# A change to a kernel

A Trainium2 kernel in raw Bass. Each change is traced through the code before it is run; then its result is given, and at the end why.

## The inputs

From the reference program:

~~~python
D_MODEL = 1024
BATCH = 1
SEQ = 256
DEPTH = 1
HEAD_DIM = 64
N_Q_HEADS = 8
N_KV_HEADS = 2
Q_GROUP = N_Q_HEADS // N_KV_HEADS
Q_WIDTH = N_Q_HEADS * HEAD_DIM
KV_WIDTH = N_KV_HEADS * HEAD_DIM
AXIS_DIM = HEAD_DIM // 2
ROPE_THETA = 10000.0
Q_BLOCK = 128
GRID_W = 64
LRU_WIDTH = D_MODEL
LRU_BLOCKS = 16
LRU_BLOCK_W = LRU_WIDTH // LRU_BLOCKS
CONV_WIDTH = 4
CONV_PAD = (1, 2)
RG_C = 8.0
N_BRANCHES = 2
IN_WIDTH = Q_WIDTH + 2 * KV_WIDTH + 2 * LRU_WIDTH + N_BRANCHES * D_MODEL
SPLITS = (Q_WIDTH, Q_WIDTH + KV_WIDTH, Q_WIDTH + 2 * KV_WIDTH,
          Q_WIDTH + 2 * KV_WIDTH + LRU_WIDTH, Q_WIDTH + 2 * KV_WIDTH + 2 * LRU_WIDTH)
N_EXPERTS = 32
TOP_K = 4
D_FF = D_MODEL
SWIGLU_LIMIT = 7.0
SWIGLU_ALPHA = 1.702
DISPATCH_BLOCK = 256
NORM_EPS = 1e-6
kernel_name = 'hybrid_gqa_rglru_moe_encoder'
_drawn_inputs = setup_inputs
def setup_inputs(seed: int = 0) -> dict:
    key = jax.random.key(seed)
    ks = jax.random.split(key, 24)
    f32 = jnp.float32
    nrm = lambda k, shape, fan_in: jax.random.normal(k, shape, f32) * (fan_in ** -0.5)
    small = lambda k, shape: 0.01 * jax.random.normal(k, shape, f32)
    gain = lambda k, shape: 1.0 + 0.05 * jax.random.normal(k, shape, f32)
    u = jax.random.uniform(ks[13], (DEPTH, 2, LRU_WIDTH), f32, 0.9, 0.999)
    s = u ** (1.0 / RG_C)
    lru_lambda = jnp.log(s) - jnp.log1p(-s)
    return {
        'x': jax.random.normal(ks[0], (BATCH, SEQ, D_MODEL), f32),
        'norm1_g': gain(ks[1], (DEPTH, D_MODEL)),
        'w_in': nrm(ks[2], (DEPTH, D_MODEL, IN_WIDTH), D_MODEL),
        'b_in': small(ks[3], (DEPTH, IN_WIDTH)),
        'q_norm_g': gain(ks[4], (DEPTH, HEAD_DIM)),
        'k_norm_g': gain(ks[5], (DEPTH, HEAD_DIM)),
        'conv_w': nrm(ks[6], (DEPTH, CONV_WIDTH, LRU_WIDTH), CONV_WIDTH),
        'conv_b': small(ks[7], (DEPTH, LRU_WIDTH)),
        'lru_wa': nrm(ks[8], (DEPTH, 2, LRU_BLOCKS, LRU_BLOCK_W, LRU_BLOCK_W), LRU_BLOCK_W),
        'lru_ba': small(ks[9], (DEPTH, 2, LRU_BLOCKS, LRU_BLOCK_W)),
        'lru_wi': nrm(ks[10], (DEPTH, 2, LRU_BLOCKS, LRU_BLOCK_W, LRU_BLOCK_W), LRU_BLOCK_W),
        'lru_bi': small(ks[11], (DEPTH, 2, LRU_BLOCKS, LRU_BLOCK_W)),
        'lru_lambda': lru_lambda,
        'w_attn_o': nrm(ks[14], (DEPTH, Q_WIDTH, D_MODEL), Q_WIDTH),
        'w_lru_o': nrm(ks[15], (DEPTH, LRU_WIDTH, D_MODEL), LRU_WIDTH),
        'w_out': nrm(ks[16], (DEPTH, D_MODEL, D_MODEL), D_MODEL),
        'norm2_g': gain(ks[17], (DEPTH, D_MODEL)),
        'w_router': nrm(ks[18], (DEPTH, D_MODEL, N_EXPERTS), D_MODEL),
        'b_router': small(ks[19], (DEPTH, N_EXPERTS)),
        'w_gu': nrm(ks[20], (DEPTH, N_EXPERTS, D_MODEL, 2 * D_FF), D_MODEL),
        'b_gu': small(ks[21], (DEPTH, N_EXPERTS, 2 * D_FF)),
        'w_down': nrm(ks[22], (DEPTH, N_EXPERTS, D_FF, D_MODEL), D_FF),
        'b_down': small(ks[23], (DEPTH, N_EXPERTS, D_MODEL)),
        'final_g': gain(ks[12], (D_MODEL,)),
    }
def setup_inputs(seed=0):
    import zlib
    import numpy as np
    out = dict(_drawn_inputs(seed))
    spreads = {}
    factors = {'q_norm_g': 3.595,
     'k_norm_g': 3.316,
     'lru_ba': 22.193,
     'lru_bi': 13.862,
     'b_gu': 8.0,
     'b_down': 8.0}
    for name, (base, spread) in spreads.items():
        noise = np.random.default_rng([zlib.crc32(name.encode()), seed]).standard_normal(out[name].shape)
        drawn = base * np.exp(spread * noise) if base else spread * noise
        out[name] = __import__('jax').numpy.asarray(drawn.astype(out[name].dtype))
    for name, factor in factors.items():
        out[name] = (out[name] * factor).astype(out[name].dtype)
    return out
~~~

## The kernel

This version passes the check below. Parts that the changes do not touch are left out, as marked.

~~~python
import numpy as np
import concourse.bass as bass
from concourse import mybir
from contextlib import ExitStack
P = 128
D = 1024
TOK = 256
T = TOK // P
KD = D // P
HD = 64
NQ, NKV = 8, 2
NH = NQ + NKV
QW, KVW = NQ * HD, NKV * HD
QKV = QW + 2 * KVW
GRID_W = 64
THETA = 10000.0
EPS = 1e-6
RG_C = 8.0
TAPS, PAD_L, PAD_R = 4, 1, 2
NE, TOPK = 32, 4
# ... lines 21 to 23 left out
CH = 4096
# ... lines 25 to 33 left out
C_G1, C_G2, C_BIN, C_CW, C_CB, C_LB, C_LAM, C_COS, C_SIN, C_BGU, C_WR = (
    0, 8, 16, 48, 80, 88, 120, 136, 264, 392, 904)
C_ALL = C_WR + KD * NE
def encoder_layer(nc, x, consts, squares, rows, pre, w_lru, w_gu, w_down, b_down, out):
    f32, f32r, bf16, i32, u32 = (mybir.dt.float32, mybir.dt.float32r, mybir.dt.bfloat16, mybir.dt.int32,
                                 mybir.dt.uint32)
    ALU, ACT, AX = mybir.AluOpType, mybir.ActivationFunctionType, mybir.AxisListType
    ctx = ExitStack()
    with ctx:
        def sb(name, shape, dt=f32):
            return ctx.enter_context(nc.sbuf_tensor(name, shape, dt))
        def sem(name):
            return ctx.enter_context(nc.semaphore(name))
# ... lines 47 to 64 left out
        qkv = late[:, KD * TOK:KD * TOK + T * QKV].rearrange("p (t w) -> p t w", t=T)
        attnT = qT
        kT = late[:, KD * TOK + T * QKV:].rearrange("p (a n) -> p a n", a=NKV)
        wrg = sb("wrg", [P, KD, NE])[:, :, :]
        tri = sb("tri", [P, 2, P], bf16)
# ... lines 70 to 76 stand in the diff
        brt = sb("brt", [P, NE])
        small = sb("small", [P, 256])
        ident, upper, ones, slotno = (sq[:, i, :] for i in range(4))
        hb = cst[:, C_BIN + 16:C_BIN + 32]
        gA = hn[:, :, :].rearrange("p t d -> p (t d)").rearrange("p (k n) -> p k n", k=KD)
        col = [0]
        def scratch(n):
            col[0] += n
# ... lines 85 to 91 stand in the diff
        lruR, lruI, lruA, lruE = (lru[:, 2048 * i:2048 * (i + 1)] for i in range(4))
        x2T = lruI.rearrange("p (t k n) -> p t k n", t=T, k=KD)
        rec_hi, rec_lo = kn(lru_r[:, 2048:4096]), kn(wide_r[:, KD * TOK:])
# ... lines 95 to 134 left out
        ps = ctx.enter_context(nc.psum_tensor("ps", [P, 8, BANK], f32))
        def half(bank, h):
            return ps[:, bank, h * TOK:(h + 1) * TOK]
        x_in, cst_in, tables_in, sq_in, bias_in, late_in, out_done_dma = (
            sem(n) for n in ("x_in", "cst_in", "tables_in", "sq_in", "bias_in", "late_in", "out_stored"))
        slot_full = [sem(f"slot_full{i}") for i in range(SLOTS)]
        extra_full = [sem(f"extra_full{i}") for i in range(2)]
        half_full = sem("half_full")
        router_in = sem("router_weights_in")
        lruw_in = sem("lru_weights_in")
        split_hi, split_lo = sem("chunk_high"), sem("chunk_low")
        h_hi, h_lo, rec_split, attn_split = (sem(n) for n in ("h_high", "h_low", "rec_split", "attn_split"))
        chunk_used = [sem(f"chunk_used{j}") for j in range(PER)]
        gu_done, dn_done = chunk_used[3], chunk_used[5]
        v_step, a_step = sem("v_step"), sem("a_step")
        sq_sum, var_inv, rstd_ok, normed = sem("sq_sum"), sem("var_inv"), sem("rstd_ok"), sem("normed")
        tposed, hT_v = sem("tposed"), sem("hT_v")
        group_done, group_read = sem("group_done"), sem("group_read")
        qkv_done, qkv_ok = sem("qkv_done"), sem("qkv_ok")
        conv_ok, conv_half = sem("conv_ok"), sem("conv_half")
        margins = sem("margins")
        gate_ps, gate_read, lru_x, lru_t, lru_w, lru_s, lru_unit = (
# ... lines 157 to 162 stand in the diff
            sem(n) for n in ("score_ps", "max_ok", "exp_ok", "prob_ok", "probT_ps", "probT_ok", "pv_ps", "attn_ok"))
        branch_ps, merged_ok, mixed_ps, x2_ok = sem("branch_ps"), sem("merged_ok"), sem("mixed"), sem("x2_ok")
        logit_ps, top_ok, ex_ok, mask_ok, rank_ps, gateT_ps, cols_ok, passes_ok, tri_ok = (
            sem(n) for n in ("logit_ps", "top_ok", "top_exp_ok", "mask_ok", "rank_ps", "gateT_ps",
                             "cols_ok", "passes_ok", "tri_ok"))
        sel_ok, xg_ps, xg_cp, xT_ps, xg_ok, gu_v, gu_a, tp_ps, tp_read, sgate_ok, sg_ps, sg_ok = (
            sem(n) for n in ("sel_ok", "xg_ps", "xg_copied", "xgT_ps", "xg_ok", "gu_copied_v", "gu_copied_a", "tp_ps",
                             "tp_read", "sel_gate_ok", "sgT_ps", "sgT_ok"))
        g_ok, sig_ok, u_ok, a1_ok, act_ok, out_ok, y_ok = (
            sem(n) for n in ("g_clamped", "sigmoid_ok", "u_clamped", "gated_ok", "act_ok", "out_ok", "y_ok"))
        fin_ok, zeros = sem("fin_ok"), sem("zeros_ok")
        mix_part = sem("mix_part")
        last_in = [sem(f"last_quarter_in{r}") for r in range(8)]
        last_out = sem("last_out_v")
        block = ctx.enter_context(nc.Block())
# ... lines 178 to 190 left out
        def extra_rows(x, r):
            return late[:, r * 2048:(r + 1) * 2048] if x == 0 else (pbuf, xr_flat)[r][:, 0:2048]
        def slot(s):
            return ring[s][:, :] if s < SLOTS - 1 else wide[:, :]
        CONSUMED = ([(group_done, 4), (group_done, 8), (qkv_done, T), (qkv_done, 2 * T)]
# ... lines 196 to 201 stand in the diff
        PLACE = [2 * (c % PAIRS) for c in range(PRE - 2)] + [LOWS, 2]
        def low(c):
            return ring_r[PLACE[c]][:, 0:WIDTH[c]]
# ... lines 205 to 218 left out
        def _(sp):
            for t in range(T):
                sp.dma_start(x_sb[:, t, :], x[t * P:(t + 1) * P, :]).then_inc(x_in, 16)
            def expert_load(k):
# ... lines 223 to 225 left out
                if i >= SLOTS:
                    n0, j0 = step_of(RING_CHUNKS[i - SLOTS])
                    sp.wait_ge(chunk_used[j0], n0 + 1 if j0 < 4 else n0 + AHEAD)
                else:
                    for freed in FREED.get(s, ()):
                        sp.wait_ge(*freed)
                if k == HALF:
                    half_load(slot(s)[:, 0:2048], k, 0, slot_full[s])
                else:
                    sp.dma_start(slot(s), expert_src(n if j < 4 else n - 1, j)).then_inc(slot_full[s], 16)
            def half_load(dst, k, r, full):
                n, j = step_of(k)
                sp.dma_start(dst, expert_src(n, j)[:, r * 2048:(r + 1) * 2048]).then_inc(full, 16)
            for c in range(PRE):
                if c == 13:
# ... lines 241 to 247 stand in the diff
                elif c >= PAIRS:
# ... lines 249 to 256 stand in the diff
                    sp.dma_start(cst[:, C_COS:C_WR], consts[:, C_COS:C_WR]).then_inc(tables_in, 16)
                    for h in range(2):
                        for b in range(2):
                            of, to = slice(64 * h, 64 * h + 64), slice(b, P, 2)
                            sp.dma_start(g2[to, 4 * h:4 * h + 4],
# ... lines 262 to 265 left out
                    sp.dma_start(ring[LOWS][:, KD * TOK:], w_lru[0]).then_inc(lruw_in, 16)
                if c == 6:
                    sp.wait_ge(gate_ps, 16)
                    sp.dma_start(ring[LOWS][:, KD * TOK:], w_lru[1]).then_inc(lruw_in, 16)
# ... lines 270 to 273 left out
            sp.dma_start(late[:, :], expert_src(n, j)).then_inc(extra_full[0], 16)
            for k in (4, 5):
                expert_load(k)
            sp.wait_ge(merged_ok, KD)
# ... lines 278 to 280 left out
            sp.wait_ge(x2_ok, 2 * T)
# ... lines 282 to 298 left out
            for j, (after, used) in enumerate(LAST_AFTER):
                sp.wait_ge(chunk_used[used], sp.snap(n_pass + after))
# ... lines 301 to 303 left out
            for n in range(2 * T):
                t, cols = n // 2, slice((n % 2) * BANK, (n % 2 + 1) * BANK)
                sp.wait_ge(fin_ok, n + 1)
                sp.dma_start(out[t * P:(t + 1) * P, cols], x_sb[:, t, cols]).then_inc(out_done_dma, 16)
            sp.wait_ge(out_done_dma, 16 * 2 * T)
        @block.scalar
        def _(act):
            act.dma_start(sq[:, :, :], squares).then_inc(sq_in, 16)
            act.dma_start(cst[:, 0:C_COS], consts[:, 0:C_COS]).then_inc(cst_in, 16)
            def sum_squares(junk, src, t):
                nc.scalar.activation(junk[:, t, :], src[:, t, :], ACT.Square,
                                     accum_out=ssum[:, t:t + 1]).then_inc(sq_sum, 1)
# ... lines 316 to 319 left out
                act.wait_ge(warm_ok, times)
                nc.scalar.activation(warm, warm, ACT.Sqrt).then_inc(warm_ok, 1)
            def split_high(c, parts=range(2)):
# ... lines 323 to 329 stand in the diff
                                         ACT.Copy).then_inc(split_hi, 1)
            def group(i):
                act.wait_ge(group_done, i + 1 if i < 4 else i // 2 * 2 + 2)
                src = half(4 + i, 0) if i < 4 else half(4 + (i // 2) % 2, i % 2)
                if i < 8:
# ... lines 335 to 337 left out
                    nc.scalar.activation(xr[:, i, PAD_L:PAD_L + TOK], src, ACT.Identity,
                                         bias=cst[:, C_BIN + i:C_BIN + i + 1]).then_inc(group_read, 1)
                elif i < 16:
                    nc.scalar.activation(gelu[:, i - 8, :], src, ACT.Identity,
                                         bias=cst[:, C_BIN + i:C_BIN + i + 1]).then_inc(group_read, 1)
                else:
# ... lines 344 to 346 left out
                    nc.scalar.activation(dst, src, ACT.Tanh, scale=0.5,
                                         bias=hb[:, i - 16:i - 15]).then_inc(group_read, 1)
            def lru_gates(u, blocks):
                if u == 1 and blocks[0] == 0:
                    act.wait_ge(lru_unit, 1)
                for c in blocks:
                    for m in range(4):
# ... lines 354 to 357 left out
                        nc.scalar.activation(dst, half(6 + (n % 4) // 2, n % 2), ACT.Tanh, scale=0.5,
                                             bias=cst[:, b:b + 1]).then_inc(gate_read, 1)
            def lru_decay(u, part):
                blocks = [((4 * d + c) * TOK, 8 * d + 4 * u + c) for d in range(2) for c in range(4)]
                if part == 0:
                    act.wait_ge(gate_read, 16 * (u + 1))
                    act.wait_ge(lam_ok, 1)
                if part == 0:
                    for o, k in blocks:
                        nc.scalar.activation(lruA[:, o:o + TOK], lruR[:, o:o + TOK], ACT.Exp, scale=lam_h[:, k:k + 1],
                                             bias=lam_h[:, k:k + 1]).then_inc(lru_x, 1)
                elif part == 1:
                    act.wait_ge(lru_x, 9 * u + 8)
                    nc.scalar.activation(lruE, lruA, ACT.Square).then_inc(lru_x, 1)
                else:
                    act.wait_ge(lru_x, 9 * (u + 1))
                    for o, k in blocks:
                        nc.scalar.activation(lruR[:, o:o + TOK], lruR[:, o:o + TOK], ACT.Tanh, scale=lam_h[:, k:k + 1],
                                             bias=lam_h[:, k:k + 1]).then_inc(lru_t, 1)
            def lru_root(u):
                act.wait_ge(lru_w, u + 1)
                nc.scalar.activation(lruE, lruE, ACT.Sqrt, scale=-0.25).then_inc(lru_s, 1)
            def copy_qk():
# ... lines 381 to 385 left out
                nc.scalar.activation(kT[:, :, :].rearrange("p a n -> p (a n)"), ps[:, 2, :], ACT.Copy).then_inc(qk_cp, 1)
# ... lines 387 to 394 left out
            nc.scalar.activation(lam_t[1], lam_t[0], ACT.Exp, scale=-1.0).then_inc(lam_e, 1)
# ... lines 396 to 398 left out
            for i in range(4, 8):
                group(i)
                if i == 5:
                    split_high(Q_CHUNK + 1)
            split_high(4)
            lru_gates(0, range(4))
            act.wait_ge(qk_inv, 1)
            nc.scalar.activation(qk_rstd, qk_rstd, ACT.Sqrt).then_inc(qk_rs, 1)
# ... lines 407 to 418 stand in the diff
            split_high(7)
# ... lines 420 to 447 stand in the diff
                    split_high(11)
            load_sqrt_table(2)
            for c in range(12, PRE):
                split_high(c)
            act.wait_ge(out_ok, 1 + AHEAD)
            act.dma_start(bdn, b_down).then_inc(late_in, 16)
            for t in range(T):
                act.wait_ge(x2_ok, 2 * t + 2)
                nc.scalar.activation(qT_flat, x2[:, t, :], ACT.Square, accum_out=ssum[:, t:t + 1]).then_inc(sq_sum, 1)
# ... lines 457 to 460 left out
            for t in range(T):
                act.wait_ge(top_ok, t + 1)
                nc.scalar.activation(ex4[:, t, :], top8[:, t, 0:TOPK], ACT.Exp, bias=nmax[:, t:t + 1],
                                     accum_out=esum[:, t:t + 1]).then_inc(ex_ok, 1)
            act.wait_ge(logit_ps, T)
            o = QKV + NH * HD
            act.dma_start(fin_g, rows[0:1, o + NE:o + NE + D].to_broadcast([P, D])).then_inc(late_in, 16)
# ... lines 468 to 472 left out
            def down_copy(n, i, bank=6, sides=range(2)):
                at_least(dn_done, n + 1 + AHEAD)
                rs = slice(64 * (i % 2), 64 * (i % 2) + 64)
# ... lines 476 to 500 left out
            for t in range(T):
                act.wait_ge(y_ok, 2 * t + 2)
                nc.scalar.activation(lruA[:, t * D:(t + 1) * D].rearrange("p (b n) -> p b n", b=2),
                                     ps[:, 2 * t:2 * t + 2, :], ACT.Square,
                                     accum_out=ssum[:, t:t + 1]).then_inc(sq_sum, 1)
                root(4 + t, slice(t, t + 1))
        @block.vector
        def _(dve):
            steps = [0]
            def link(ins):
                steps[0] += 1
                ins.then_inc(v_step, 1)
                dve.wait_ge(v_step, steps[0])
# ... lines 514 to 544 left out
            def split_high(c):
                dve.wait_ge(*landed(c))
                link(high_part(high(c), whole(c)))
            def split_low(c):
                if c not in CAST_V:
                    dve.wait_ge(split_hi, casts_before(c) + 2)
                low_part(low(c), whole(c), high(c)).then_inc(split_lo, 1)
            lam = cst[:, C_LAM:C_LAM + 16]
            link(nc.vector.tensor_scalar(lam_t[0], lam, -1.0, None, ALU.mult))
            nc.vector.tensor_tensor(lam_t[0], lam_t[0], lam, ALU.max).then_inc(lam_e, 1)
# ... lines 555 to 560 left out
            split_low(0)
            split_low(1)
            dve.wait_ge(lam_e, 2)
            link(nc.vector.tensor_scalar(lam_t[2], lam_t[1], 2.0, None, ALU.add))
# ... lines 565 to 579 stand in the diff
                    split_low(Q_CHUNK + 1)
                dve.wait_ge(group_read, c + 1)
                w = [cst[:, C_CW + 8 * j + c:C_CW + 8 * j + c + 1] for j in range(TAPS)]
                b = cst[:, C_CB + c:C_CB + c + 1]
                link(nc.vector.tensor_scalar(xc[:, c, :], xr[:, c, 0:TOK], w[0], b, ALU.mult, ALU.add))
                for j in range(1, TAPS):
                    ins = nc.vector.scalar_tensor_tensor(out=xc[:, c, :], in0=xr[:, c, j:j + TOK], scalar=w[j],
                                                         in1=xc[:, c, :], op0=ALU.mult, op1=ALU.add)
                    if j < TAPS - 1:
# ... lines 589 to 595 stand in the diff
                if n == T:
                    split_low(4)
                dve.wait_ge(qkv_done, n + 1)
                w = QW if part == 0 else 2 * KVW
                o = 0 if part == 0 else QW
                nc.vector.tensor_tensor(qkv[:, t, o:o + w], ps[:, 2 * t + part, 0:w], bqkv[:, o:o + w],
                                        ALU.add).then_inc(qkv_ok, 1)
            dve.wait_ge(qkv_ok, 2 * T)
            E2 = T * NH * HD
# ... lines 605 to 635 stand in the diff
                link(nc.vector.tensor_tensor(qk4[:, t], v2, v3, ALU.add))
            kd = k_twice.rearrange("p (t g r d) -> p t g r d", t=T, g=NKV, r=2)
            for t in range(T):
                ins = nc.vector.tensor_copy(
                    kd[:, t], qkv[:, t, QW:QW + KVW].rearrange("p (g d) -> p g d", g=NKV).unsqueeze(2)
                    .to_broadcast([P, NKV, 2, HD]))
                ins.then_inc(rot_ok, 1)
            rows = lambda b: b.rearrange("p (d c n) -> p d c n", d=2, c=4)
            def lru_input(u):
                dve.wait_ge(gate_read, 16 * (u + 1))
                for d in range(2):
                    link(nc.vector.scalar_tensor_tensor(out=rows(lruI)[:, d], in0=rows(lruI)[:, d], scalar=1.0,
                                                        in1=xc[:, 4 * u:4 * u + 4, :], op0=ALU.add, op1=ALU.mult))
            def lru_square(u):
                dve.wait_ge(lru_t, 8 * (u + 1))
                nc.vector.scalar_tensor_tensor(out=lruE, in0=lruE, scalar=1.0, in1=lruR, op0=ALU.add,
                                               op1=ALU.mult).then_inc(lru_w, 1)
            def lru_scaled(u):
                dve.wait_ge(lru_s, u + 1)
                link(nc.vector.tensor_tensor(lruI, lruI, lruE, ALU.mult))
            def lru_scan(u):
                for c in range(4):
                    for d in range(2):
                        a, b, h = rows(lruA)[:, d, c, :], rows(lruI)[:, d, c, :], rows(lruR)[:, d, c, :]
                        if d == 1:
                            a, b, h = a[:, ::-1], b[:, ::-1], h[:, ::-1]
                        nc.vector.tensor_tensor_scan(h, a, b, 0.0, ALU.mult, ALU.add).then_inc(v_step, 1)
                        steps[0] += 1
                dve.wait_ge(v_step, steps[0])
            def lru_sum(u):
                nc.vector.tensor_tensor(xc[:, 4 * u:4 * u + 4, :], rows(lruR)[:, 0], rows(lruR)[:, 1],
                                        ALU.add).then_inc(lru_unit, 1)
            def recurrent_branch():
                dve.wait_ge(lru_unit, 2)
                dve.wait_ge(gelu_ok, 1)
                nc.vector.tensor_tensor(xc, xc, gelu[:, :, :], ALU.mult).then_inc(lru_unit, 1)
            def recurrent_split():
                dve.wait_ge(lru_unit, 3)
                link(high_part(rec_hi, xc))
                low_part(rec_lo, xc, rec_hi).then_inc(rec_split, 1)
            lru_input(0)
            split_low(6)
            lru_square(0)
            lru_scaled(0)
            lru_scan(0)
            lru_sum(0)
            dve.wait_ge(qk_tp, 3)
            dve.wait_ge(router_in, 8 * 16)
# ... lines 684 to 734 stand in the diff
            split_low(11)
            for g in range(KD):
                o = (g % 2) * TOK
                dve.wait_ge(branch_ps, g + 1)
                nc.vector.scalar_tensor_tensor(out=m_a[:, o:o + TOK], in0=gA[:, g, :], scalar=1.0,
                                               in1=half(4 + g % 2, 0), op0=ALU.add, op1=ALU.mult)
# ... lines 741 to 757 left out
            def second_residual(n):
# ... lines 759 to 763 left out
                nc.vector.scalar_tensor_tensor(out=x2_cols(t, h), in0=as_cols(ps[:, n, :]), scalar=0.5,
                                               in1=as_cols(x_sb[:, t, h * BANK:(h + 1) * BANK]), op0=ALU.mult,
                                               op1=ALU.add).then_inc(x2_ok, 1)
# ... lines 767 to 784 left out
            def first_ranks(t):
# ... lines 786 to 788 left out
                link(nc.vector.tensor_scalar(rank_col[:, t, 0:NE], ranked[:, t, :], -FAR, None, ALU.add))
                nc.vector.tensor_scalar(sel_next[:, t, :], slotno[:, 0:CAP], rank_col[:, t, 0:1], rstd[:, t:t + 1],
                                        ALU.is_equal, ALU.mult).then_inc(sel_ok, 1)
            for n in range(3):
                second_residual(n)
# ... lines 794 to 800 stand in the diff
            top_experts(0)
            first_ranks(0)
            top_values(1)
# ... lines 804 to 810 left out
            nc.vector.tensor_reduce(gate, hotg.rearrange("p t k e -> p t e k"), AX.X, ALU.add).then_inc(mask_ok, 1)
# ... lines 812 to 826 left out
            nc.vector.tensor_scalar(passes[:, 1:2], rnd, float(NE), -float(UNROLL), ALU.mult, ALU.add).then_inc(passes_ok, 1)
# ... lines 828 to 842 left out
            def step(n, i, last=False):
# ... lines 844 to 860 left out
                if isinstance(n, int):
                    bias = cst[:, C_BGU + 16 * n:C_BGU + 16 * (n + 1)]
                else:
                    bias = cst[:, bass.ds(dve.snap((n & (NE - 1)) * 16) + C_BGU, 16)]
                nc.vector.tensor_tensor(gub.rearrange("p (j n) -> p j n", j=16),
                                        ps[:, 4:6, :].rearrange("p b (j n) -> p (b j) n", n=CAP),
                                        bias.unsqueeze(2).to_broadcast([P, 16, CAP]), ALU.add).then_inc(tp_read, 1)
# ... lines 868 to 872 left out
                nc.vector.scalar_tensor_tensor(out=gv[:, :, 1, :], in0=gv[:, :, 1, :], scalar=1.0, in1=gv[:, :, 0, :],
                                               op0=ALU.add, op1=ALU.mult).then_inc(a1_ok, 1)
# ... lines 875 to 890 left out
            for t in range(T):
                inverse_variance(ssum[:, t:t + 1], 2 * T + t + 1)
                dve.wait_ge(rstd_ok, 4 + t)
                for h in range(2):
# ... lines 895 to 900 stand in the diff
                pe.wait_ge(split_lo, c + 1)
            def product(dst, sides, start=True, stop=True):
                for q, (a, b) in enumerate(((0, 0), (1, 0), (0, 1))):
                    for k, (st, mv) in enumerate(sides):
# ... lines 905 to 973 left out
            for j in range(2):
                for jj in range(2):
                    for t in range(T):
                        a = 2 * j + jj
                        ins = nc.tensor.transpose(ps[:, j, jj * TOK + t * P:jj * TOK + (t + 1) * P],
                                                  qkv[:, t, a * P:(a + 1) * P], ident)
                ins.then_inc(qk_tp, 1)
            for g in range(NKV):
                for t in range(T):
                    ins = nc.tensor.transpose(ps[:, 2, g * TOK + t * P:g * TOK + (t + 1) * P], kd[:, t, g, :], ident)
# ... lines 984 to 1030 stand in the diff
                first = 12 * g
                if g == 0:
                    pe.wait_ge(rec_split, 1)
# ... lines 1034 to 1149 left out
            def gate_up(n, i, j):
                c = chunk_no(n, j) if isinstance(n, int) else j - 2
                if isinstance(n, int) and c in EXTRA:
                    x = EXTRA.index(c)
                    pe.wait_ge(extra_full[x], 16 * (x + 1))
                    rows = [extra_rows(x, r) for r in range(2)]
                else:
                    s = ring_ready(c, n, i)
                    rows = [slot(s)[:, r * 2048:(r + 1) * 2048] for r in range(2)]
# ... lines 1159 to 1257 left out
def _layouts(a):
# ... lines 1259 to 1262 left out
    for m, w in enumerate((a["lru_wa"][0, 0], a["lru_wi"][0, 0], a["lru_wa"][0, 1], a["lru_wi"][0, 1])):
        for r in range(2):
            rs = slice(64 * r, 64 * r + 64)
            gates[:, rs, m, :, rs] = w[r::2].reshape(2, 4, 64, 64).transpose(0, 2, 1, 3)
    kv = w_in[:, :, QW:QKV].reshape(P, -1)
    kv = np.concatenate([kv, np.zeros((P, CH - kv.shape[1]), np.float32)], axis=1)
    rest = [w_in[:, :, o + 1024 + 512 * i:o + 1536 + 512 * i] for i in range(6)]
    mix = [w.transpose(1, 0, 2) for w in a["w_out"][0].reshape(2, 4, P, D)]
    both = np.concatenate([a["w_lru_o"][0], a["w_attn_o"][0]]).reshape(12, P, KD, P).transpose(1, 2, 0, 3)
    both = both.reshape(P, 3, CH).transpose(1, 0, 2)
# ... lines 1273 to 1275 left out
    rows = TOK // GRID_W
# ... lines 1277 to 1281 left out
    cos = np.concatenate([np.cos(ang_r)] * 2 + [np.cos(ang_c)] * 2, axis=1).astype(f32)
    sin = np.concatenate([-np.sin(ang_r), np.sin(ang_r), -np.sin(ang_c), np.sin(ang_c)], axis=1).astype(f32)
# ... lines 1284 to 1312 left out
~~~

## The check

Each version is built for the chip and then run in the instruction-level simulator with its race detector on. The run must end, and the outputs must be finite and agree with the reference within bounds. A version can fail by a data race, a semaphore race, a deadlock, NaN or inf, wrong values, a read of memory that it has not written, or a refusal by the build. The simulator fills memory that was never written with NaN and refuses most reads of bytes that still belong to an earlier tile.

## Change 1, to the kernel above

~~~diff
--- before.py
+++ after.py
@@ -70,7 +70,10 @@
         pbuf = sb("pbuf", [P, 4 * T * TOK])
         prob = pbuf[:, 0:2 * T * TOK].rearrange("p (a t n) -> p a t n", a=2, t=T)
         probT = pbuf[:, 2 * T * TOK:].rearrange("p (a t n) -> p a t n", a=2, t=T)
-        bqkv, gains = pbuf[:, 0:QKV], pbuf[:, QKV:QKV + NH * HD]
+        bqkv, gain_q, gain_k = pbuf[:, 0:QKV], pbuf[:, QKV:QKV + HD], pbuf[:, QKV + HD:QKV + 2 * HD]
+        rope_tab = pbuf[:, QKV + 2 * HD:QKV + 2 * HD + 4 * T * HD]
+        cos_q, sin_q, cos_k, sin_k = (rope_tab[:, T * HD * i:T * HD * (i + 1)].rearrange("p (t d) -> p t d", t=T)
+                                      for i in range(4))
         k_twice = pbuf[:, QKV + NH * HD:QKV + NH * HD + T * NKV * P]
         cst = sb("cst", [P, C_ALL])
         sq = sb("sq", [P, 4, P])
@@ -85,7 +88,7 @@
             return small[:, col[0] - n:col[0]]
         ssum, rstd = scratch(2), scratch(2)
         qk_rstd = scratch(T * NH)
-        lam_h, lam_f = scratch(16), scratch(16)
+        lam_h, q_scale = scratch(16), scratch(T * NH)
         warm = scratch(1)
         lam_t = [scratch(16) for _ in range(4)]
         neg_max, exp_sum = scratch(4), scratch(4)
@@ -157,6 +160,7 @@
             sem(n) for n in ("lru_gate_ps", "lru_gate_read", "lru_exp", "lru_t", "lru_w", "lru_s", "lru_unit"))
         gelu_ok, xT_v, xT_a, wrg_ok, warm_ok = (
             sem(n) for n in ("gelu_ok", "x2T_v", "x2T_a", "router_weights_ok", "warm_ok"))
+        tables_ok, scale_ok = sem("rope_tables_ok"), sem("q_scale_ok")
         lam_e, lam_ok, hb_ok = sem("lam_exp"), sem("lam_ok"), sem("half_bias_ok")
         qk_inv, qk_rs, rot_ok, qk_tp, qk_cp = sem("qk_inv"), sem("qk_rs"), sem("rot_ok"), sem("qk_tposed"), sem("qk_copied")
         score_ps, max_ok, exp_ok, prob_ok, pT_ps, pT_ok, pv_ps, attn_ok = (
@@ -196,6 +200,7 @@
                     + [(group_done, 12 + 4 * i) for i in range(6)])
         IN_CHUNK, Q_CHUNK, BR_CHUNK, MIX_CHUNK = [0, 1, 4, 5, 6, 7, 8, 9], 2, [10, 11, 13], [12, 14]
         CAST_V = (5, 9)
+        SCORES_AT, VALUES_FROM, VALUES_AT = (16, 19, 22, 25), (19, 22, 25, 28), (21, 23, 26, 29)
         def casts_before(c):
             return 2 * sum(b not in CAST_V for b in range(c))
         WIDTH = [KD * 2 * KVW if c == Q_CHUNK + 1 else CH for c in range(PRE)]
@@ -241,7 +246,7 @@
                     sp.wait_ge(group_done, 32)
                     sp.wait_ge(gate_ps, 32)
                 elif c == 14:
-                    sp.wait_ge(pv_ps, NQ)
+                    sp.wait_ge(pv_ps, NQ // 2)
                     half_load(extra_rows(1, 0), EXTRA[1], 0, extra_full[1])
                     half_load(wide[:, 0:2048], 3, 0, slot_full[SLOTS - 1])
                     sp.wait_ge(branch_ps, 3)
@@ -249,8 +254,9 @@
                     sp.wait_ge(*CONSUMED[c - PAIRS])
                 sp.dma_start(whole(c), pre[c, :, 0:WIDTH[c]]).then_inc(slot_full[PLACE[c]], 16)
                 if c == 1:
-                    sp.dma_start(pbuf[:, 0:QKV + NH * HD], rows[0:1, 0:QKV + NH * HD].to_broadcast([P, QKV + NH * HD])
+                    sp.dma_start(pbuf[:, 0:QKV + HD], rows[0:1, 0:QKV + HD].to_broadcast([P, QKV + HD])
                                  ).then_inc(bias_in, 16)
+                    sp.dma_start(gain_k, rows[0:1, QKV + QW:QKV + QW + HD].to_broadcast([P, HD])).then_inc(bias_in, 16)
                     o = QKV + NH * HD
                     sp.dma_start(brt[:, :], rows[0:1, o:o + NE].to_broadcast([P, NE])).then_inc(bias_in, 16)
                 if c == 2:
@@ -323,7 +329,7 @@
                 act.wait_ge(*landed(c))
                 if c == 13:
                     act.wait_ge(lru_unit, 3)
-                    act.wait_ge(pv_ps, NQ)
+                    act.wait_ge(pv_ps, NQ // 2)
                 w = WIDTH[c] // 2
                 for i in parts:
                     nc.scalar.activation(high(c)[:, i * w:(i + 1) * w], whole(c)[:, i * w:(i + 1) * w],
@@ -407,12 +413,15 @@
             split_high(6)
             for i in range(8, 14):
                 group(i)
-                if i % 2 == 1:
-                    lru_decay(0, i // 2 - 4)
+                if i == 9:
+                    lru_decay(0, 0)
+                if i == 11:
+                    lru_decay(0, 1)
+                    lru_decay(0, 2)
             copy_qk()
+            lru_root(0)
             for i in range(14, 16):
                 group(i)
-            lru_root(0)
             act.wait_ge(group_read, 16)
             gelu_all = gelu[:, :, :].rearrange("p k n -> p (k n)")
             nc.scalar.activation(gelu_all, gelu_all, ACT.Gelu_apprx_tanh).then_inc(gelu_ok, 1)
@@ -420,28 +429,36 @@
             for i in range(16, 32):
                 if 17 <= i < 21:
                     lru_gates(1, [i - 17])
-                s = i - 18
-                if 0 <= s - 2 < NQ:
-                    h = s - 2
-                    act.wait_ge(pT_ps, h + 1)
-                    nc.scalar.activation(probT[:, h % 2, :, :].rearrange("p a n -> p (a n)"), ps[:, 2, :],
+                if i in VALUES_FROM:
+                    j = VALUES_FROM.index(i)
+                    act.wait_ge(pT_ps, j + 1)
+                    if j >= 1:
+                        act.wait_ge(pv_ps, j)
+                    nc.scalar.activation(pbuf[:, 2 * T * TOK:], ps[:, 2:4, :].rearrange("p b n -> p (b n)"),
                                          ACT.Copy).then_inc(pT_ok, 1)
-                if 0 <= s < NQ:
-                    act.wait_ge(max_ok, s + 1)
-                    for t in range(T):
-                        b = (s % 2) * T + t
-                        nc.scalar.activation(prob[:, s % 2, t, :], ps[:, s % 2, t * TOK:(t + 1) * TOK], ACT.Exp,
-                                             bias=neg_max[:, b:b + 1], scale=HD ** -0.5,
-                                             accum_out=exp_sum[:, b:b + 1]).then_inc(exp_ok, 1)
+                if i in SCORES_AT:
+                    j = SCORES_AT.index(i)
+                    act.wait_ge(max_ok, j + 1)
+                    if j >= 1:
+                        act.wait_ge(pT_ps, j)
+                    for a in range(2):
+                        for t in range(T):
+                            b, h = a * T + t, t * NH + 2 * j + a
+                            nc.scalar.activation(prob[:, a, t, :], ps[:, a, t * TOK:(t + 1) * TOK], ACT.Exp,
+                                                 bias=neg_max[:, b:b + 1], scale=q_scale[:, h:h + 1],
+                                                 accum_out=exp_sum[:, b:b + 1]).then_inc(exp_ok, 1)
                 if i % 2 == 1:
                     group(i - 1)
                     group(i)
-                if 20 <= i < 23:
-                    lru_decay(1, i - 20)
-                if i == 24:
+                if i == 20:
+                    lru_decay(1, 0)
+                if i == 21:
+                    lru_decay(1, 1)
+                    lru_decay(1, 2)
+                if i == 23:
                     lru_root(1)
-                if i in (18, 19):
-                    split_high(8, [i - 18])
+                if i in (17, 18):
+                    split_high(8, [i - 17])
                 if i in (26, 27):
                     split_high(10, [i - 26])
                 if i == 30:
@@ -565,15 +582,15 @@
             link(nc.vector.reciprocal(lam_t[2], lam_t[2]))
             link(nc.vector.tensor_tensor(lam_t[1], lam_t[1], lam_t[2], ALU.mult))
             link(nc.vector.tensor_tensor(lam_t[2], lam_t[1], lam_t[1], ALU.mult))
-            link(nc.vector.tensor_scalar(lam_t[3], lam_t[2], 1.0 / 17, 1.0 / 15, ALU.mult, ALU.add))
-            for q in (13, 11, 9, 7, 5, 3, 1):
-                link(nc.vector.tensor_tensor(lam_t[3], lam_t[3], lam_t[2], ALU.mult))
-                link(nc.vector.tensor_scalar(lam_t[3], lam_t[3], 1.0 / q, None, ALU.add))
-            link(nc.vector.tensor_tensor(lam_t[3], lam_t[3], lam_t[1], ALU.mult))
-            link(nc.vector.tensor_scalar(lam_t[0], lam, 0.0, RG_C, ALU.min, ALU.mult))
-            link(nc.vector.tensor_scalar(lam_t[3], lam_t[3], 2 * RG_C, None, ALU.mult))
-            link(nc.vector.tensor_tensor(lam_f, lam_t[0], lam_t[3], ALU.subtract))
-            nc.vector.tensor_scalar(lam_h, lam_f, 0.5, None, ALU.mult).then_inc(lam_ok, 1)
+            link(nc.vector.tensor_scalar(lam_t[3], lam_t[2], 1.0 / 17, None, ALU.mult))
+            for q in (15, 13, 11, 9, 7, 5, 3):
+                link(nc.vector.scalar_tensor_tensor(out=lam_t[3], in0=lam_t[3], scalar=1.0 / q, in1=lam_t[2],
+                                                    op0=ALU.add, op1=ALU.mult))
+            link(nc.vector.scalar_tensor_tensor(out=lam_t[3], in0=lam_t[3], scalar=1.0, in1=lam_t[1],
+                                                op0=ALU.add, op1=ALU.mult))
+            link(nc.vector.tensor_scalar(lam_t[0], lam, 0.0, 0.5 * RG_C, ALU.min, ALU.mult))
+            nc.vector.scalar_tensor_tensor(out=lam_h, in0=lam_t[3], scalar=-RG_C, in1=lam_t[0],
+                                           op0=ALU.mult, op1=ALU.add).then_inc(lam_ok, 1)
             split_low(Q_CHUNK)
             for c in range(KD):
                 if c == 4:
@@ -589,7 +606,7 @@
                         link(ins)
                     else:
                         ins.then_inc(conv_ok, 1)
-            dve.wait_ge(bias_in, 32)
+            dve.wait_ge(bias_in, 48)
             dve.wait_ge(tables_in, 16)
             for n in range(2 * T):
                 part, t = n // T, n % T
@@ -605,31 +622,32 @@
             qk4 = qkv[:, :, 0:NH * HD].rearrange("p t (h d) -> p t h d", h=NH)
             E1 = NH * HD
             w1 = xr_flat[:, 0:E2]
-            v1 = w1.rearrange("p (t h d) -> p t h d", t=T, h=NH)
             v2, v3 = (w.rearrange("p (h d) -> p h d", h=NH) for w in (xr_flat[:, E2:E2 + E1], pbuf[:, 0:E1]))
             dve.wait_ge(conv_ok, KD)
-            link(nc.vector.tensor_tensor(v1, qk4, qk4, ALU.mult))
+            link(nc.vector.tensor_tensor(w1.rearrange("p (t h d) -> p t h d", t=T, h=NH), qk4, qk4, ALU.mult))
             link(nc.vector.tensor_reduce(qk_rstd, w1.rearrange("p (g d) -> p g d", d=HD), AX.X, ALU.add))
             link(nc.vector.tensor_scalar(qk_rstd, qk_rstd, 1.0 / HD, EPS, ALU.mult, ALU.add))
             nc.vector.reciprocal(qk_rstd, qk_rstd).then_inc(qk_inv, 1)
             split_high(5)
             split_low(5)
             dve.wait_ge(qk_rs, 1)
+            dve.wait_ge(tables_ok, 6)
+            kv = qkv[:, :, QW:QW + KVW].rearrange("p t (g d) -> p t g d", g=NKV)
+            r_k = qk_rstd.rearrange("p (t h) -> p t h", t=T)[:, :, NQ:NH]
+            link(nc.vector.tensor_tensor(kv, kv, r_k.unsqueeze(3).to_broadcast([P, T, NKV, HD]), ALU.mult))
+            nc.vector.tensor_scalar(q_scale, qk_rstd, HD ** -0.5, None, ALU.mult).then_inc(scale_ok, 1)
+            sides = ((slice(0, NQ), NQ, cos_q, sin_q), (slice(NQ, NH), NKV, cos_k, sin_k))
             for t in range(T):
-                r = qk_rstd[:, t * NH:(t + 1) * NH].unsqueeze(2).to_broadcast([P, NH, HD])
-                link(nc.vector.tensor_tensor(v1[:, t], qk4[:, t], r, ALU.mult))
-                link(nc.vector.tensor_tensor(v1[:, t], v1[:, t], gains[:, :].rearrange("p (h d) -> p h d", h=NH),
-                                             ALU.mult))
-                cos = cst[:, C_COS + t * HD:C_COS + (t + 1) * HD].unsqueeze(1).to_broadcast([P, NH, HD])
-                link(nc.vector.tensor_tensor(v2, v1[:, t], cos, ALU.mult))
-                Q4 = HD // 4
-                s5 = v1[:, t].rearrange("p h (a b i) -> p h a b i", a=2, b=2)
+                s5 = qk4[:, t].rearrange("p h (a b i) -> p h a b i", a=2, b=2)
                 d5 = v3.rearrange("p h (a b i) -> p h a b i", a=2, b=2)
-                for b in range(2):
+                for hs, n, cos, sin in sides:
+                    nc.vector.tensor_tensor(v2[:, hs], qk4[:, t, hs], cos[:, t].unsqueeze(1).to_broadcast([P, n, HD]),
+                                            ALU.mult).then_inc(v_step, 1)
+                    steps[0] += 1
+                    sin4 = sin[:, t].rearrange("p (a b i) -> p a b i", a=2, b=2)
                     for a in range(2):
-                        o = C_SIN + t * HD + (2 * a + b) * Q4
-                        sin = cst[:, o:o + Q4].unsqueeze(1).to_broadcast([P, NH, Q4])
-                        nc.vector.tensor_tensor(d5[:, :, a, b, :], s5[:, :, a, 1 - b, :], sin,
+                        nc.vector.tensor_tensor(d5[:, hs, a], s5[:, hs, a, ::-1, :],
+                                                sin4[:, a].unsqueeze(1).to_broadcast([P, n, 2, HD // 4]),
                                                 ALU.mult).then_inc(v_step, 1)
                         steps[0] += 1
                 dve.wait_ge(v_step, steps[0])
@@ -684,51 +702,49 @@
             nc.vector.tensor_tensor(wrg, cst[:, C_WR:C_WR + KD * NE].rearrange("p (k e) -> p k e", k=KD),
                                     g2.unsqueeze(2).to_broadcast([P, KD, NE]),
                                     ALU.mult).then_inc(wrg_ok, 1)
-            def head_max(h):
-                b = (h % 2) * T
-                dve.wait_ge(score_ps, h + 1)
-                link(nc.vector.tensor_reduce(neg_max[:, b:b + T], ps[:, h % 2, :].rearrange("p (t n) -> p t n", t=T),
-                                             AX.X, ALU.max))
-                nc.vector.tensor_scalar(neg_max[:, b:b + T], neg_max[:, b:b + T], -(HD ** -0.5), None,
-                                        ALU.mult).then_inc(max_ok, 1)
-            def head_norm(h):
-                b = (h % 2) * T
-                dve.wait_ge(exp_ok, T * (h + 1))
-                link(nc.vector.reciprocal(exp_sum[:, b:b + T], exp_sum[:, b:b + T]))
-                for t in range(T):
-                    nc.vector.tensor_scalar(prob[:, h % 2, t, :], prob[:, h % 2, t, :], exp_sum[:, b + t:b + t + 1],
-                                            None, ALU.mult).then_inc(prob_ok, 1)
+            dve.wait_ge(scale_ok, 1)
+            def pair_max(j):
+                dve.wait_ge(score_ps, j + 1)
+                link(nc.vector.tensor_reduce(neg_max, ps[:, 0:2, :].rearrange("p a (t n) -> p (a t) n", t=T), AX.X, ALU.max))
+                by_head = lambda b: b.rearrange("p (a t) -> p a t", a=2)
+                nc.vector.scalar_tensor_tensor(out=by_head(neg_max), in0=by_head(neg_max), scalar=-1.0,
+                                               in1=q_scale.rearrange("p (t h) -> p h t", t=T)[:, 2 * j:2 * j + 2, :],
+                                               op0=ALU.mult, op1=ALU.mult).then_inc(max_ok, 1)
+            def pair_norm(j):
+                dve.wait_ge(exp_ok, 2 * T * (j + 1))
+                link(nc.vector.reciprocal(exp_sum, exp_sum))
+                for a in range(2):
+                    for t in range(T):
+                        b = a * T + t
+                        nc.vector.tensor_scalar(prob[:, a, t, :], prob[:, a, t, :], exp_sum[:, b:b + 1],
+                                                None, ALU.mult).then_inc(prob_ok, 1)
             def pair_attn(j):
-                dve.wait_ge(pv_ps, 2 * j + 2)
-                nc.vector.tensor_copy(attnT[:, j, :], half(3, 0)).then_inc(attn_ok, 1)
-            for s in range(NQ + 3):
-                if 1 <= s <= NQ:
-                    head_norm(s - 1)
-                if s < NQ:
-                    head_max(s)
-                if s >= 4 and s % 2 == 0:
-                    pair_attn((s - 4) // 2)
-                if s == 0:
-                    split_low(7)
-                if s == 2:
-                    split_low(8)
-                if s == 3:
-                    lru_input(1)
-                if s == 5:
-                    lru_square(1)
-                if s == 6:
-                    split_high(9)
-                    split_low(9)
-                if s == 7:
-                    lru_scaled(1)
-                if s == 8:
-                    lru_scan(1)
-                    split_low(10)
-                if s == 9:
-                    lru_sum(1)
-                    recurrent_branch()
-                if s == 10:
-                    recurrent_split()
+                dve.wait_ge(pv_ps, j + 1)
+                nc.vector.tensor_copy(attnT[:, j, :], half(6, j % 2)).then_inc(attn_ok, 1)
+            pair_max(0)
+            pair_norm(0)
+            split_low(7)
+            pair_max(1)
+            pair_norm(1)
+            lru_input(1)
+            split_low(8)
+            pair_attn(0)
+            pair_max(2)
+            pair_norm(2)
+            lru_square(1)
+            split_high(9)
+            split_low(9)
+            pair_attn(1)
+            pair_max(3)
+            lru_scaled(1)
+            pair_norm(3)
+            lru_scan(1)
+            pair_attn(2)
+            lru_sum(1)
+            recurrent_branch()
+            split_low(10)
+            recurrent_split()
+            pair_attn(3)
             dve.wait_ge(attn_ok, NQ // 2)
             link(high_part(attn_hi, attnT[:, :, :]))
             low_part(attn_lo, attnT[:, :, :], attn_hi).then_inc(attn_split, 1)
@@ -794,7 +810,7 @@
             transposed_copy(0)
             inverse_variance(ssum[:, 0:1], T + 1)
             second_residual(3)
-            dve.wait_ge(bias_in, 32)
+            dve.wait_ge(bias_in, 48)
             top_values(0)
             transposed_copy(1)
             inverse_variance(ssum[:, 1:2], T + 2)
@@ -895,6 +911,20 @@
                     cols = slice(h * BANK, (h + 1) * BANK)
                     nc.vector.scalar_tensor_tensor(out=x_sb[:, t, cols], in0=ps[:, 2 * t + h, :], scalar=rstd[:, t:t + 1],
                                                    in1=fin_g[:, cols], op0=ALU.mult, op1=ALU.mult).then_inc(fin_ok, 1)
+        @block.gpsimd
+        def _(pool):
+            pool.wait_ge(bias_in, 48)
+            pool.wait_ge(tables_in, 16)
+            halves = lambda b: b.rearrange("p t (a b i) -> p t a b i", a=2, b=2)
+            cos_in, sin_in = (cst[:, o:o + T * HD].rearrange("p (t d) -> p t d", t=T) for o in (C_COS, C_SIN))
+            for gain, cos, sin in ((gain_q, cos_q, sin_q), (gain_k, cos_k, sin_k)):
+                nc.gpsimd.tensor_tensor(cos, cos_in, gain.unsqueeze(1).to_broadcast([P, T, HD]),
+                                        ALU.mult).then_inc(tables_ok, 1)
+                other = gain.rearrange("p (a b i) -> p a b i", a=2, b=2)
+                for b in range(2):
+                    nc.gpsimd.tensor_tensor(halves(sin)[:, :, :, b], halves(sin_in)[:, :, :, b],
+                                            other[:, :, 1 - b].unsqueeze(1).to_broadcast([P, T, 2, HD // 4]),
+                                            ALU.mult).then_inc(tables_ok, 1)
         @block.tensor
         def _(pe):
             def chunk_in(c):
@@ -984,47 +1014,50 @@
             ins.then_inc(qk_tp, 1)
             for i in range(14, 16):
                 group(i)
-            def scores(h):
-                rs = slice(64 * (h % 2), 64 * (h % 2) + 64)
-                if h >= 2:
-                    pe.wait_ge(exp_ok, T * (h - 1))
+            def scores(j):
+                if j >= 1:
+                    pe.wait_ge(exp_ok, 2 * T * j)
                 for t in range(T):
-                    ins = nc.tensor.matmul(ps[:, h % 2, t * TOK:(t + 1) * TOK], qT[rs, h // 2, t * P:(t + 1) * P],
-                                           kT[rs, h // (NQ // NKV), :], start=True, stop=True)
+                    for a in range(2):
+                        rs = slice(64 * a, 64 * a + 64)
+                        ins = nc.tensor.matmul(ps[:, a, t * TOK:(t + 1) * TOK], qT[rs, j, t * P:(t + 1) * P],
+                                               kT[rs, 2 * j // (NQ // NKV), :], start=True, stop=True)
                 ins.then_inc(score_ps, 1)
-            def prob_transposes(h):
-                pe.wait_ge(prob_ok, T * (h + 1))
-                if h >= 1:
-                    pe.wait_ge(pT_ok, h)
+            def prob_transposes(j):
+                pe.wait_ge(prob_ok, 2 * T * (j + 1))
+                if j >= 1:
+                    pe.wait_ge(pT_ok, j)
+                for a in range(2):
+                    for kt in range(T):
+                        for t in range(T):
+                            ins = nc.tensor.transpose(ps[:, 2 + a, kt * TOK + t * P:kt * TOK + (t + 1) * P],
+                                                      prob[:, a, t, kt * P:(kt + 1) * P], ident)
+                ins.then_inc(pT_ps, 1)
+            def values(j):
+                o = QW + KVW + 2 * j // (NQ // NKV) * HD
+                pe.wait_ge(pT_ok, j + 1)
+                if j == 0:
+                    pe.wait_ge(gate_read, 32)
+                if j >= 2:
+                    pe.wait_ge(attn_ok, j - 1)
                 for kt in range(T):
-                    for t in range(T):
-                        ins = nc.tensor.transpose(ps[:, 2, kt * TOK + t * P:kt * TOK + (t + 1) * P],
-                                                  prob[:, h % 2, t, kt * P:(kt + 1) * P], ident)
-                ins.then_inc(pT_ps, 1)
-            def values(h):
-                g = h // (NQ // NKV)
-                o = QW + KVW + g * HD
-                pe.wait_ge(pT_ok, h + 1)
-                if h >= 2:
-                    pe.wait_ge(attn_ok, h // 2)
-                for kt in range(T):
-                    ins = nc.tensor.matmul(ps[64 * (h % 2):64 * (h % 2) + 64, 3, 0:TOK],
-                                           qkv[:, kt, o:o + HD], probT[:, h % 2, kt, :],
-                                           start=(kt == 0), stop=(kt == T - 1))
+                    for a in range(2):
+                        ins = nc.tensor.matmul(ps[64 * a:64 * a + 64, 6, j % 2 * TOK:(j % 2 + 1) * TOK],
+                                               qkv[:, kt, o:o + HD], probT[:, a, kt, :],
+                                               start=(kt == 0), stop=(kt == T - 1))
                 ins.then_inc(pv_ps, 1)
             for i in range(16, 32):
                 group(i)
                 if 17 <= i < 21:
                     lru_gate_products(1, [i - 17])
-                s = i - 18
-                if s == 0:
+                if i == SCORES_AT[0]:
                     pe.wait_ge(qk_cp, 3)
-                if 0 <= s - 2 < NQ:
-                    prob_transposes(s - 2)
-                if 0 <= s < NQ:
-                    scores(s)
-                if 0 <= s - 3 < NQ:
-                    values(s - 3)
+                if i in VALUES_FROM:
+                    prob_transposes(VALUES_FROM.index(i))
+                if i in SCORES_AT:
+                    scores(SCORES_AT.index(i))
+                if i in VALUES_AT:
+                    values(VALUES_AT.index(i))
             BLOCKS = CH // P
             w_br = [chunk(c, BLOCKS) for c in BR_CHUNK]
             def branches(g):
~~~

### Trace

1. Hunks in order.
- `pbuf` views: `gain_q` 768:832, `gain_k` 832:896, `rope_tab` 896:1408; `k_twice` stays 1408:1920.
- `lam_f` (16) becomes `q_scale` (20) in `small`.
- New `tables_ok`, `scale_ok`; schedules `SCORES_AT`, `VALUES_FROM`, `VALUES_AT`.
- SP and `split_high(13)`: `pv_ps` threshold 4; `bias_in` gets three DMAs.
- ACT: `lru_decay`, `lru_root`, `split_high(8)` move; Exp and probT copy per pair, banks 0:2 and 2:4.
- DVE: lambda polynomial refolded, `bias_in` 48, rope from tables, `pair_max/norm/attn`, new order.
- New GpSimd block writes `rope_tab`.
- PE: scores banks 0/1, transposes banks 2/3, values bank 6.

2. `bias_in` and tables. Three DMAs make 48, and every printed wait is 48. With `rows` holding eight q gains then k gains, `QKV + QW` = 1280 is the first k gain; the layout lines are left out. Pool increments `tables_ok` 2 × 3 = 6 times, its instructions write disjoint bytes, and DVE waits `tables_ok, 6`. `v3` = `pbuf[0:640]` misses the gains and tables. Does Exp into `prob` (`pbuf[0:1024]`) hit Pool's reads of the gains? Exp follows `max_ok`, a DVE increment after the `tables_ok` wait, so no. The probT copy over 1024:2048 follows `pT_ps`, behind PE's transposes of `kd`.

3. Arithmetic. Old: rot(x·r·g). New: x[i]·g[i]·cos[i] + x[swap i]·g[swap i]·sin[i], given by `other[:, :, 1 - b]` and the `::-1` on the b axis. k is scaled by `r_k` under `link` first. For q, r is a positive per-token factor, and scores have query tokens on partitions, so `scale=q_scale[:, h:h + 1]` with h = t·10 + 2j + a fits. The bias is −max·q_scale with `in1` indexed [a, t], matching b = a·T + t. Lambda: both forms give 4·min(lam,0) − 8·z·P(z²). KV group `2 * j // 4` is 0,0,1,1. ACT's read of `q_scale` is behind `max_ok`, after `dve.wait_ge(scale_ok, 1)`. `small` grows by 4 columns; the full list is left out.

4. Operand shapes. `d5[:, hs, a]` is [P, n, 2, 16], Pool's `halves(sin)[:, :, :, b]` is [P, 2, 2, 16]: three free dims, all SBUF for Pool. DVE's reduce reads one PSUM input over two banks. Score matmuls with a = 0, 1 are different row tiles and write different banks 0 and 1. Values for a = 0, 1 share bank 6 on partitions 0:64 and 64:128, different quadrants, so each `start` clears only its own bits.

5. Banks 0/1. `scores(1)` waits `exp_ok` 4, the four Exps of pair 0, which follow `max_ok`, so both readers are finished. `scores(3)` waits 12. Exp(j) waits `pT_ps, j` before overwriting `prob`. Does Exp(1)'s `accum_out` overwrite `exp_sum` under `pair_norm(0)`? `pT_ps` 1 needs `prob_ok` 4, all of `pair_norm(0)`: ordered. `pair_max(1)` rewrites `neg_max` after `pair_norm(0)` waited `exp_ok` 4.

6. Banks 2/3. `prob_transposes(j)` waits `pT_ok, j`; the copy waits `pT_ps, j + 1` and `pv_ps, j` before overwriting `probT`. Each pair of accesses has its wait.

7. Bank 6, newly shared. Gate reads by ACT are closed by `pe.wait_ge(gate_read, 32)` in `values(0)` at i=21. Then writes and reads alternate halves:
- j=0, i=21: PE writes columns 0:256; `pair_attn(0)` reads `half(6, 0)` after `pv_ps` 1.
- j=1, i=23: PE writes 256:512, waiting only `pT_ok` 2.
- j=2, i=26: writes 0:256, waits `attn_ok` 1.
- j=3, i=29: writes 256:512, waits `attn_ok` 2.

The bytes are disjoint, but the Trainium skill, PSUM — Partial Sum Buffer, states that two engines on one bank × quadrant collide even on disjoint columns. Is `values(j)` ordered after `pair_attn(j-1)` some other way?

8. j=1. `values(1)` needs `pT_ok` 2 ← `pT_ps` 2 ← `prob_ok` 8, which is `pair_norm(1)`. On DVE the order is `pair_norm(1)`, `lru_input(1)`, `split_low(8)`, `pair_attn(0)`, so this chain ends before the read. Other PE waits before `values(1)`: `scores(2)` waits `exp_ok` 8 (ACT), groups 20–23 use chunk 7, whose `split_low(7)` is earlier still. ACT's copy for j=1 waits `pv_ps` 1, a PE event. ACT's waits through i=22 (`max_ok` 2, `gate_read`, `lru_x`) involve nothing after `pair_attn(0)`; the `max_ok` 3 wait at i=22 stands after the copy. In the other direction `pair_attn(0)` waits only `pv_ps` 1. No printed line orders DVE's read of bank 6 against PE's write into bank 6, all four quadrants. The old code had `pe.wait_ge(attn_ok, h // 2)` before reuse of bank 3.

9. j=2, 3. `values(2)` needs `prob_ok` 12, `pair_norm(2)`, while `pair_attn(1)` comes after `lru_square(1)` and the splits of chunk 9; `attn_ok` 1 covers only pair 0. Chunk 8 for groups 24–27 needs `split_low(8)`, earlier. So the gap repeats. `values(3)` at i=29 needs `pair_norm(3)` and `attn_ok` 2; `pair_attn(2)` follows `lru_scan(1)`, a long stretch, and is again unordered. Timing may separate the accesses: `pair_attn(0)` follows `lru_input(1)` closely after `gate_read` 32, near `values(0)`, with PE group 22 and 23 before `values(1)`. The ordering is still absent three times.

10. Progress. ACT i=16: Exp(0) needs `scores(0)`, which needs `qk_cp` 3, issued earlier. `group(16)` needs `group_done` 18, PE group 17, which needs chunk 6. `split_high(8)` sits at i=17,18 and needs chunk 8 landed; its load waits a `CONSUMED` entry for an earlier chunk. DVE `split_low(7)` precedes PE group 20; `scores(1)` at i=19 comes first. ACT i=21: `group(21)` before `lru_decay(1, 1)`. ACT i=22: copy needs `pT_ps` 2 and `pv_ps` 1, both supplied; Exp(2) needs `pair_max(2)`, after `pair_attn(0)` with `pv_ps` 1. `lru_square(1)` needs `lru_t` 16 from i=21; `lru_root(1)` at i=23 follows Exp(2). i=25: copy needs `pair_norm(2)`; Exp(3) needs `pair_max(3)`, after `split_high(9)` and `pair_attn(1)` with `pv_ps` 2 from i=23. PE group 28 needs `split_low(9)`, done. `pair_attn(2)` needs i=26, `pair_attn(3)` i=29. No cycle appears; the waits inside PE's `group` are left out.

11. `lru_root(0)` moved before groups 14, 15: it needs `lru_w` 1 ← `lru_t` 8 from i=11 and `split_low(6)` ← `split_high(6)`, earlier on ACT. `lru_decay` parts 1 and 2 keep their `lru_x` waits 8/9 and 17/18. `attnT[:, j]` overwrites `qT[:, j]` after `pv_ps` j+1, later than `scores(j)`.

12. Weighing. Arithmetic, counts and progress hold. The one fault found is the unordered DVE read of one half of bank 6 against the PE write of the other half. Byte ranges are disjoint, so a check by address alone would let it through; a check by bank would flag it at `values(1)` or a later pair. The forecast is a PSUM bank conflict.

Verdict before the run: it fails with a data race (chance of passing: 38 in 100).

### Result

The version failed with a data race.

~~~text
PsumBankConflict: PSUM bank conflict (core 0): PE WRITE(ps) and the earlier DVE READ(ps) both use PSUM bank 6, partitions 0-31, and nothing orders them: the earlier instruction is DVE instruction #132 and engine PE is only synchronized with DVE instructions through #128.
Prior Instruction I-1146 : DVE TensorCopy wait:S[pv_ps]>=1 out=[dt.float32@qT_set:[[1024, 128], [1, 256]]] in=[dt.float32@ps_set+3072:[[4096, 128], [1, 256]]]  update:S[attn_ok]++1
Current Instruction I-2918 :  PE Matmult wait:S[probT_ok]>=2 out=[dt.float32@ps_set+3328:[[4096, 64], [1, 256]]] in=[dt.float32@pbuf_set+1024:[[2048, 128], [1, 256]], dt.float32@late_set+2688:[[4096, 128], [1, 64]]] start_tensor_calc=True stop_tensor_calc=False tile_size=(128, 64) tile_position=(0, 0) 
~~~

## Trying a fix

Steps 7 to 9 found it: DVE #132, `pair_attn(0)`, reads bank 6 unordered against the `values(1)` write at 3328; PE knows DVE through #128. `values(j)` must wait for every earlier pair, `attn_ok` at j, which closes `values(2)` and `values(3)` too.

~~~diff
--- before.py
+++ after.py
@@ -1039,6 +1039,6 @@
                 if j == 0:
                     pe.wait_ge(gate_read, 32)
-                if j >= 2:
-                    pe.wait_ge(attn_ok, j - 1)
+                if j >= 1:
+                    pe.wait_ge(attn_ok, j)
                 for kt in range(T):
                     for a in range(2):
~~~

Each bank 6 write now follows the previous pair's read. The new risk is a cycle: `pair_attn(0)`, `pair_attn(1)` and `pair_attn(2)` need `pv_ps` 1, 2 and 3 from i=21, 23 and 26, and their earlier DVE waits rest on work before i=23, 26 and 29. No count changes. Left-out waits in `group` and a second hidden conflict are the remaining doubt, but a pass is likely. Chance of passing: 84 in 100.

The patched version passed the check.

The pass confirms the order for the simulator; the patched version was not run on a chip. The patch cures the fault: each `values(j)` from j = 1 now follows `pair_attn(j-1)`. It gives up the overlap of that copy with the next value products, which two halves of one bank never allowed on the same quadrants. The waits at j = 2 and 3 were not tested alone.

## Why change 1 failed

The rule is the message's, and the Trainium skill, PSUM — Partial Sum Buffer, agrees: two engines on one bank × quadrant need an order, even on disjoint columns. Before the change, `pe.wait_ge(attn_ok, h // 2)` ordered each reuse of bank 3 after the previous pair's copy. On a chip, if the two accesses overlap in time, that page gives `PSUM_COLLISION` and wrong data for the reader; no chip run is shown.

The trace in hindsight. Step 8 decided it: it followed the wait of `values(1)` back to `pair_norm(1)` and found `pair_attn(0)` later on DVE, the pair the message names. The result settles step 12's doubt between a check by address and a check by bank: the checker goes by bank. It also settles step 9's timing doubt: the missing order alone is reported. The gaps at j = 2 and 3 were not run past the first report; the patched version closes them with the same wait. Steps 2, 3 and 10 rested partly on left-out lines: the layout of `rows`, the scratch list, PE's `group` waits.

To carry over. When a change double-buffers a matmul output in two column halves of one PSUM bank, check that each write is ordered against the other engine's read of the previous half, not only after the read two turns back. A wait that lags by two turns is enough by itself only for buffers in different banks or quadrants.
